# A change to a kernel

A Trainium2 kernel in raw Bass. Each change is traced through the code before it is run; then its result is given, and at the end why.

## The inputs

From the reference program:

~~~python
D_MODEL = 1024
BATCH = 1
SEQ = 256
DEPTH = 2
N_A_LAYERS = DEPTH // 2
N_B_LAYERS = DEPTH - N_A_LAYERS
EPS = 1e-6
PLE_DIM = 256
D_FF = ((8 * D_MODEL // 3 + 255) // 256) * 256
A_KEY_DIM = 128
A_HEADS = D_MODEL // A_KEY_DIM
A_VAL_DIM = D_MODEL // A_HEADS
A_WIDTH = A_HEADS * A_KEY_DIM
A_CHUNK = 64
B_HEADS = 16
B_NOPE = 128
B_ROPE = 64
B_VDIM = 128
B_Q_LORA = 512
B_KV_LORA = 256
Q_BLOCK = 128
ROPE_THETA = 10000.0
HEAD_DIM = 64
SB_HEADS = 8
MOBA_HEADS = 8
SB_WIDTH = SB_HEADS * HEAD_DIM
MOBA_WIDTH = MOBA_HEADS * HEAD_DIM
SB_Q_BLOCK = 128
MOBA_BLOCK = 256
MOBA_TOPK = 3
MOBA_Q_CHUNK = 128
ROPE_THETA_2 = 500000.0
ROPE_DIM = HEAD_DIM // 4
D_FF_2 = -(-8 * D_MODEL // (3 * 256)) * 256
DEEPNORM_ALPHA = (2 * DEPTH) ** 0.25
DEEPNORM_BETA = (8 * DEPTH) ** -0.25
LN_EPS = 1e-5
IN_COLS = 3 * SB_WIDTH + 3 * MOBA_WIDTH + 2 * D_MODEL
_drawn_inputs = setup_inputs
def setup_inputs(seed=0):
    out = dict(first_inputs(seed))
    for name, value in second_inputs(seed + 1).items():
        if name != "x":
            out[name + "_2"] = value
    return out
def setup_inputs(seed=0):
    import zlib
    import numpy as np
    out = dict(_drawn_inputs(seed))
    spreads = {}
    factors = {'a_out_gain': 5.269,
     'kv_norm_in': 8.0,
     'kv_latent_norm': 8.0,
     'b_q_norm': 8.0,
     'final_norm': 2.798}
    for name, (base, spread) in spreads.items():
        noise = np.random.default_rng([zlib.crc32(name.encode()), seed]).standard_normal(out[name].shape)
        drawn = base * np.exp(spread * noise) if base else spread * noise
        out[name] = __import__('jax').numpy.asarray(drawn.astype(out[name].dtype))
    for name, factor in factors.items():
        out[name] = (out[name] * factor).astype(out[name].dtype)
    return out
~~~

## The kernel

This version passes the check below. Parts that the changes do not touch are left out, as marked.

~~~python
from contextlib import ExitStack, contextmanager
import numpy as np
import concourse.bass as bass
from concourse import mybir
F32 = mybir.dt.float32
F32R = mybir.dt.float32r
I32 = mybir.dt.int32
U32 = mybir.dt.uint32
ALU = mybir.AluOpType
ACT = mybir.ActivationFunctionType
AX = mybir.AxisListType
P = 128
S = 256
TB = S // P
D = 1024
KD = D // P
# ... lines 17 to 37 left out
GAIN_ROWS = [("norm_gains", 64), ("kv_norm_in", 8), ("kv_latent_norm", 2), ("b_q_norm", 4),
             ("a_out_gain", 1), ("a_lb_logits", 16)]
# ... lines 40 to 56 left out
        at, w = CONST_AT[name]
# ... lines 58 to 182 left out
        self.sems, self.n, self.rate, self.i = sems, {k: -v for k, v in behind.items()}, None, None
# ... lines 184 to 190 left out
        before, unit, units = dict(self.n), self.n.get("unit", 0), rate.get("unit", 0)
# ... lines 192 to 199 left out
    def repeat(self, engine, body, start, end, peel_last=False):
        before = dict(self.n)
# ... lines 202 to 210 left out
        before = dict(self.n)
# ... lines 212 to 225 left out
sigmoids_ready q_ready forget_ready log_ready decay_in_ready decay_ready
level_in_ready level_done level_merged cross_done cross_ready o_done o_dev_ready o_gated
kn_ready v_ready qn_ready qr_raw_ready qr_rotated qr_ready scores_done max_ready exp_ready
kn_done out_gate_ready forget_done probs_ready probs_turned probsT0_ready probsT1_ready attn_done
# ... lines 230 to 232 left out
def build(nc, x, p, positions, norm_gains, a_lb_logits, a_out_gain, kv_norm_in, kv_latent_norm, b_q_norm,
          final_norm, ln_mix_g_2, ln_mix_b_2, ln_ffn_g_2, ln_ffn_b_2, weights, const, out, stop_after=None):
    ctx = ExitStack()
    with ctx:
# ... lines 237 to 281 left out
        wk = ctx.enter_context(nc.psum_tensor("wk", [P, 4, 512], F32))
        sems = {name: ctx.enter_context(nc.semaphore(name)) for name in SIGNALS}
# ... lines 284 to 287 left out
        def gcol(name, n=0):
            c = GAIN_AT[name] + n
            return gains[:, c:c + 1]
# ... lines 291 to 340 left out
        def is_at(h, k):
            return isinstance(h, int) and h == k
        block = ctx.enter_context(nc.Block())
        @block.sync
        def _(sp):
# ... lines 346 to 350 left out
                sem, value = at("lo_ready")
# ... lines 352 to 359 left out
            def mixer(heads):
                units(2)
                at.pipeline(sp, lambda h: units(2 * (not is_at(h, heads - 1)) + (not is_at(h, 0))), heads)
                unit()
            def setup():
                sp.dma_start(kc[:, :], const).then_inc(sems["const_landed"], 16)
                sp.dma_start(res[:, :, :], x[0].rearrange("(t p) d -> p t d", p=P)).then_inc(sems["x_landed"], 16)
                views = {"norm_gains": norm_gains.rearrange("l i (k d) -> (l i k) d", d=P),
# ... lines 368 to 370 left out
                         "a_out_gain": a_out_gain, "a_lb_logits": a_lb_logits.rearrange("l (k d) -> (l k) d", d=P)}
# ... lines 372 to 420 left out
        def _(pe):
            at = Follow(sems)
            def next_unit():
                slot = at.n.get("unit", 0) % RING
                at.n["unit"] = at.n.get("unit", 0) + 1
                pe.wait_ge(*at("hi_ready"))
                pe.wait_ge(*at("lo_ready"))
                return slot
# ... lines 429 to 434 left out
            def wt(slot, shape):
                k, n = shape
                return [t[:, slot, 0:k * n].rearrange("p (k n) -> p k n", k=k) for t in (w_hi, w_lo)]
            def done(ins):
                ins.then_inc(sems["unit_done"], 1)
# ... lines 440 to 451 left out
                            last = nc.tensor.transpose(wk[:, banks[b], f * S + tb * P:f * S + (tb + 1) * P],
                                                       src[:, tb, c:c + P], ident)
                    last.then_inc(sems["turned"], 1)
                pe.wait_ge(*at("features_hi", nf // 2))
                pe.wait_ge(*at("features_lo", nf // 2))
            def norm(name, n):
                turn(tok, KD, (0, 1, 2, 3))
            def turn_residual():
                turn(res, KD, (0, 1, 2, 3))
            def close(nk, first, slot=None):
                if slot is None:
                    slot = next_unit()
                w = wt(slot, (nk, D))
                for k in range(nk):
                    for tb in range(TB):
                        lhs = [t[:, k, tb * P:(tb + 1) * P] for t in (hT_hi, hT_lo)]
                        for half in range(2):
                            last = product(acc[:, 2 * tb + half, :], lhs,
                                           [t[:, k, half * 512:(half + 1) * 512] for t in w],
                                           start=first and k == 0, stop=True)
                done(last)
            def ffn(second, last=False):
                def half(k0):
                    slot = next_unit()
                    w = wt(slot, (4, 2 * FC))
                    for tb in range(TB):
                        for k in range(4):
                            ins = product(wk[:, tb, :], [t[:, k0 + k, tb * P:(tb + 1) * P] for t in (fT_hi, fT_lo)],
                                          [t[:, k, :] for t in w], start=k0 + k == 0, stop=k0 + k == KD - 1)
                        if tb:
                            done(ins)
                        elif k0:
                            ins.then_inc(sems["gate_up_done"], 1)
                def turn_hidden():
                    for f in range(2):
                        for tb in range(TB):
                            last = nc.tensor.transpose(wk[:, 2, f * S + tb * P:f * S + (tb + 1) * P],
                                                       hid[:, tb, f * P:(f + 1) * P], ident)
                    last.then_inc(sems["hidden_turned"], 1)
                def down(first):
                    pe.wait_ge(*at("hidden_hi"))
                    pe.wait_ge(*at("hidden_lo"))
                    close(2, first)
                def body(j):
                    pe.wait_ge(*at("hidden_ready", 2))
                    half(0)
                    turn_hidden()
                    half(4)
                    down(isinstance(j, int) and j == 1)
                half(0)
                half(4)
                at.repeat(pe, body, 1, NFF)
                pe.wait_ge(*at("hidden_ready", 2))
                turn_hidden()
                pe.wait_ge(*at("hidden_hi"))
                pe.wait_ge(*at("hidden_lo"))
                close(2, False)
            def hgrn():
                def feature_major(c):
                    for k in range(KD):
                        last = product(wk[:, 0, c * S:(c + 1) * S], [t[:, k, c * P:(c + 1) * P] for t in head_w[0]],
                                       [t[:, k, :] for t in (fT_hi, fT_lo)], start=k == 0, stop=k == KD - 1)
                    return last
                def token_major():
                    w = wt(next_unit(), (KD, 2 * P))
                    for tb in range(TB):
                        for k in range(KD):
                            last = product(wk[:, 1, tb * S:(tb + 1) * S],
                                           [t[:, k, tb * P:(tb + 1) * P] for t in (fT_hi, fT_lo)],
                                           [t[:, k, :] for t in w], start=k == 0, stop=k == KD - 1)
                    done(last)
                def level_scores(r):
                    for i in range(2):
                        n = 2 * r + i
                        for tb in range(TB):
                            c = slice(tb * P, (tb + 1) * P)
                            a, b = (k_sb[:, 0, c], q_sb[:, 0, c]) if n == 0 else \
                                (levels[:, n - 1, c], levels[:, n - 1, c])
                            last = whole(wk[:, 2 + r % 2, (2 * i + tb) * P:(2 * i + tb + 1) * P], a, b, True, True)
                    last.then_inc(sems["level_done"], 1)
# ... lines 532 to 537 stand in the diff
                        pe.wait_ge(*at("hidden_hi"))
                        pe.wait_ge(*at("hidden_lo"))
                    level_scores(1)
                    pe.wait_ge(*at("v_ready"))
# ... lines 542 to 552 stand in the diff
                    level_scores(3)
                    if not is_at(h, 0):
                        close(1, is_at(h, 1), closing)
                    if more:
                        pe.wait_ge(*at("sigmoids_ready", 2))
                        done(feature_major(0))
                    pe.wait_ge(*at("level_merged", 2))
                    pe.wait_ge(*at("cross_ready"))
                    whole(wk[:, 2, 0:P], at_sb[:, 0, :], v_sb[:, 0, 0:P], True, True)
                    whole(wk[:, 2, P:2 * P], at_sb[:, 1, :], v_sb[:, 1, 0:P], True, False)
                    whole(wk[:, 2, P:2 * P], cross[:, :], v_sb[:, 0, 0:P], False, True).then_inc(sems["o_done"], 1)
                    if more:
                        token_major()
                    pe.wait_ge(*at("o_gated", 2))
                    for tb in range(TB):
                        last = nc.tensor.transpose(wk[:, 3, tb * P:(tb + 1) * P], hid[:, tb, 0:P], ident)
                    last.then_inc(sems["hidden_turned"], 1)
                head_w[0] = wt(next_unit(), (KD, 2 * P))
                feature_major(1).then_inc(sems["forget_done"], 1)
                pe.wait_ge(*at("sigmoids_ready", 2))
                done(feature_major(0))
                token_major()
                at.pipeline(pe, body, A_HEADS)
                pe.wait_ge(*at("hidden_hi"))
                pe.wait_ge(*at("hidden_lo"))
                close(1, False)
            def ple(layer):
                if layer == 0:
                    pe.wait_ge(*at("p_landed", 32))
                for f in range(2):
                    for tb in range(TB):
                        last = nc.tensor.transpose(wk[:, 2, f * S + tb * P:f * S + (tb + 1) * P],
                                                   p_sb[:, layer, tb, f * P:(f + 1) * P], ident)
                last.then_inc(sems["p_turned"], 1)
                for c in range(4):
                    w = wt(next_unit(), (2, D))
                    for k in range(2):
                        for tb in range(TB):
                            for half in range(2):
                                last = product(acc[:, 2 * tb + half, :],
                                               [t[:, 2 * c + k, tb * P:(tb + 1) * P] for t in (fT_hi, fT_lo)],
                                               [t[:, k, half * 512:(half + 1) * 512] for t in w],
                                               start=c + k == 0, stop=c == 3 and k == 1)
                    done(last)
                pe.wait_ge(*at("p_hi"))
                pe.wait_ge(*at("p_lo"))
                w = wt(next_unit(), (2, D))
                for k in range(2):
                    for tb in range(TB):
                        for half in range(2):
                            last = product(wk[:, 2 * tb + half, :],
                                           [t[:, k, tb * P:(tb + 1) * P] for t in (pT_hi, pT_lo)],
                                           [t[:, k, half * 512:(half + 1) * 512] for t in w],
                                           start=k == 0, stop=k == 1)
                done(last)
            def latent():
                w = wt(next_unit(), (KD, B_KV))
                for tb in range(TB):
                    for k in range(KD):
                        last = product(wk[:, 0, tb * S:(tb + 1) * S],
                                       [t[:, k, tb * P:(tb + 1) * P] for t in (fT_hi, fT_lo)],
                                       [t[:, k, :] for t in w], start=k == 0, stop=k == KD - 1)
                done(last)
                w = wt(next_unit(), (KD, P))
                for k in range(KD):
                    last = product(wk[:, 1, 0:S], [t[:, k, :] for t in w],
                                   [t[:, k, :] for t in (fT_hi, fT_lo)], start=k == 0, stop=k == KD - 1)
                done(last)
                pe.wait_ge(*at("kr_raw_ready"))
                whole(wk[:, 1, S:2 * S], kcol("rotate_mla"), kr_raw[:, :], True, True).then_inc(sems["kr_rotated"], 1)
                turn(tok, 2, (2,))
                pe.wait_ge(*at("kr_ready"))
            def softmax_turn():
                pe.wait_ge(*at("probs_ready", 4))
                for h in range(2):
                    for dst, src in ((0, 0), (P, P), (2 * P, 2 * P)):
                        last = nc.tensor.transpose(wk[:, 2 + h, dst:dst + P], prob[:, h, src:src + P], ident)
                    last.then_inc(sems["probs_turned"], 1)
            def softmax_turned():
                pe.wait_ge(*at("probsT0_ready"))
                pe.wait_ge(*at("probsT1_ready"))
            def mla():
                for k0 in (0, 4):
                    w = wt(next_unit(), (4, B_Q))
# ... lines 637 to 642 left out
                def queries():
                    w = wt(next_unit(), (4, 384))
# ... lines 645 to 653 left out
                def keys():
                    w = wt(next_unit(), (2, 512))
# ... lines 656 to 670 left out
                def body(j):
                    more = not is_at(j, B_HEADS // 2 - 1)
                    pe.wait_ge(*at("kn_ready"))
                    if not is_at(j, 0):
# ... lines 675 to 683 left out
                    if not is_at(j, 0):
                        close(2, is_at(j, 1))
# ... lines 686 to 707 left out
            def branch(kind, layer):
                def queries_keys():
                    w = wt(next_unit(), (KD, 2 * P))
# ... lines 711 to 715 left out
                def values():
                    w = wt(next_unit(), (KD, P))
# ... lines 718 to 728 left out
                def close_before(j):
                    pe.wait_ge(*at("hidden_hi"))
                    pe.wait_ge(*at("hidden_lo"))
                    if kind == "moba" and is_at(j, 1):
                        pe.wait_ge(*at("branch_ready", 4))
                    close(1, is_at(j, 1))
                def body_sb(j):
                    more = not is_at(j, C_HEADS // 2 - 1)
# ... lines 737 to 741 left out
                    if not is_at(j, 0):
# ... lines 743 to 760 left out
                def body_moba(j):
                    more = not is_at(j, C_HEADS // 2 - 1)
# ... lines 763 to 769 left out
                    if not is_at(j, 0):
# ... lines 771 to 786 left out
            def merge(layer):
                for q in range(4):
# ... lines 789 to 791 left out
                    for k0 in (0, 4):
                        w = wt(next_unit(), (4, 512))
# ... lines 794 to 801 left out
                for c in range(4):
                    w = wt(next_unit(), (2, D))
# ... lines 804 to 816 left out
        def _(act):
# ... lines 818 to 842 left out
                act.activation(lower[:, 0:2, :], lower[:, 0:2, :], ACT.Exp).then_inc(sems["bounds_exp"], 1)
                act.wait_ge(*at("angle_ready"))
                act.activation(mla_sin[:, :], ang[:, 2, :], ACT.Sin).then_inc(sems["sin_ready"], 1)
                act.activation(mla_cos[:, :], ang[:, 3, :], ACT.Sin).then_inc(sems["sin_ready"], 1)
            def deviation(n, eps):
                act.wait_ge(*at("square_ready"))
                act.activation(stat[:, 2:2 + n], stat[:, 0:n], ACT.Sqrt, bias=eps_sb[:, eps:eps + 1])\
                    .then_inc(sems["deviation_ready"], 1)
            def turn(nf, banks, hi, name=None, c0=0):
                for b in range(nf // 2):
                    act.wait_ge(*at("turned"))
                    if name is None:
                        act.copy(hi[:, 2 * b:2 * b + 2, :], wk[:, banks[b], :].rearrange("p (f n) -> p f n", f=2))\
                            .then_inc(sems["features_hi"], 1)
                        continue
                    for f in range(2):
                        last = upper(hi[:, 2 * b + f, :], wk[:, banks[b], f * S:(f + 1) * S],
                                     gcol(name, c0 + 2 * b + f))
                    last.then_inc(sems["features_hi"], 1)
            def norm(name, c0):
                deviation(TB, 0)
                turn(KD, (0, 1, 2, 3), fT_hi, name, c0)
            def turn_residual():
                turn(KD, (0, 1, 2, 3), fT_hi)
            def layer_norm(n):
                deviation(TB, 1)
            def final_norm():
                deviation(TB, 0)
            def hidden(src, nk=2, scale=None):
                upper(hT_hi[:, 0:nk, :], src.rearrange("p (f n) -> p f n", f=nk), scale)\
                    .then_inc(sems["hidden_hi"], 1)
            def ffn(second, last=False):
                def gate():
                    act.wait_ge(*at("gate_up_done"))
                    act.activation(silu[:, 0, :], wk[:, 0, 0:FC], ACT.Silu).then_inc(sems["silu_ready"], 1)
                    unit_done()
                    act.activation(silu[:, 1, :], wk[:, 1, 0:FC], ACT.Silu).then_inc(sems["silu_ready"], 1)
                    split()
                def body(j):
                    unit_done()
                    act.wait_ge(*at("hidden_turned"))
                    hidden(wk[:, 2, :])
                    split()
                    gate()
                    unit_done()
                    split()
                unit_done()
                split()
                gate()
                at.repeat(act, body, 1, NFF, peel_last=True)
                act.wait_ge(*at("hidden_turned"))
                hidden(wk[:, 2, :])
                unit_done()
                split()
            def hgrn():
                def forget():
                    act.wait_ge(*at("forget_done"))
                    act.activation(f_sb[:, 0, :], wk[:, 0, S:2 * S], ACT.Sigmoid).then_inc(sems["sigmoids_ready"], 1)
                    act.activation(f_sb[:, 1, :], wk[:, 0, S:2 * S], ACT.Sigmoid, scale=-1.0)\
                        .then_inc(sems["sigmoids_ready"], 1)
                def logarithms():
                    act.wait_ge(*at("forget_ready"))
                    act.activation(lg_sb[:, :], f_sb[:, 0, :], ACT.Ln).then_inc(sems["log_ready"], 1)
                def queries():
                    unit_done()
                    act.activation(q_sb[:, 0, :], wk[:, 0, 0:S], ACT.Copy, scale=A_DIM ** -0.5)\
                        .then_inc(sems["q_ready"], 1)
                    split()
                def decays():
                    for n in range(0, LEVELS, 4):
                        act.wait_ge(*at("decay_in_ready"))
                        act.activation(levels[:, n:n + 4, :], levels[:, n:n + 4, :], ACT.Exp)\
                            .then_inc(sems["decay_ready"], 1)
                def inputs():
                    unit_done()
                    act.copy(v_sb[:, :, 0:P], wk[:, 1, :].rearrange("p (t n) -> p t n", t=TB)[:, :, 0:P])\
                        .then_inc(sems["v_ready"], 1)
                    split()
                def out_gates():
                    act.activation(sg_sb[:, :, 0:P], wk[:, 1, :].rearrange("p (t n) -> p t n", t=TB)[:, :, P:2 * P],
# ... lines 923 to 932 stand in the diff
                        split()
                    if more:
                        queries()
                    act.wait_ge(*at("o_done"))
                    for tb in range(TB):
                        last = act.activation(rot1[:, tb, 0:P], wk[:, 2, tb * P:(tb + 1) * P], ACT.Square,
                                              scale=A_DIM ** -0.5, accum_out=stat[:, tb:tb + 1])
                    seq(last)
                    seq(act.activation(stat[:, 2:4], stat[:, 0:2], ACT.Ln, bias=eps_sb[:, 0:1]))
                    act.activation(stat[:, 4:6], stat[:, 2:4], ACT.Exp, scale=-0.5)\
                        .then_inc(sems["o_dev_ready"], 1)
                    if more:
                        decays()
                        inputs()
                    act.wait_ge(*at("hidden_turned"))
                    hidden(wk[:, 3, 0:S], 1, gcol("a_out_gain"))
                    if more:
                        out_gates()
                forget()
                logarithms()
                queries()
                decays()
                inputs()
                out_gates()
                at.pipeline(act, body, A_HEADS)
                unit_done()
                split()
            def ple(layer):
                act.wait_ge(*at("p_turned"))
                act.copy(pT_hi[:, :, :], wk[:, 2, :].rearrange("p (f n) -> p f n", f=2)).then_inc(sems["p_hi"], 1)
                for c in range(4):
                    unit_done()
                    if c == 3:
                        for b in range(4):
                            act.activation(gate_sb[:, b // 2, (b % 2) * 512:(b % 2 + 1) * 512], acc[:, b, :],
                                           ACT.Sigmoid).then_inc(sems["ple_gate_ready"], 1)
                    split()
                unit_done()
                split()
            def latent():
                unit_done()
                split()
                unit_done()
                act.copy(kr_raw[:, :], wk[:, 1, 0:S]).then_inc(sems["kr_raw_ready"], 1)
                deviation(TB, 0)
                split()
                turn(2, (2,), cT_hi, "kv_latent_norm")
            def softmax(scale):
                act.wait_ge(*at("max_ready"))
                for h in range(2):
                    for seg, (a, b) in enumerate(((0, P), (P, SEG))):
                        c = 2 * seg + h
                        last = act.activation(prob[:, h, a:b], sc[:, h, a:b], ACT.Exp, bias=stat[:, 4 + c:5 + c],
                                              scale=scale, accum_out=stat[:, 8 + c:9 + c])
                last.then_inc(sems["exp_ready"], 1)
            def first_probs():
                act.wait_ge(*at("probs_turned"))
                act.copy(probT[:, 0, :], wk[:, 2, 0:SEG]).then_inc(sems["probsT0_ready"], 1)
                at("probs_turned")
            def mla():
                unit_done()
                split()
                unit_done()
                deviation(TB, 0)
                split()
                turn(4, (2, 3), fT_hi, "b_q_norm")
                def queries():
                    unit_done()
                    act.copy(qr_sb[:, :], wk[:, 1, 0:S]).then_inc(sems["qr_raw_ready"], 1)
                    act.copy(q_sb[:, :, :], wk[:, 0, :].rearrange("p (h n) -> p h n", h=2))\
                        .then_inc(sems["qn_ready"], 1)
                def keys():
                    act.wait_ge(*at("kn_done"))
                    act.copy(k_sb[:, :, :], wk[:, 0, :].rearrange("p (h n) -> p h n", h=2))\
                        .then_inc(sems["kn_ready"], 1)
                def body(j):
                    more = not is_at(j, B_HEADS // 2 - 1)
                    softmax((B_NOPE + B_ROPE) ** -0.5)
                    if not is_at(j, 0):
                        unit_done()
# ... lines 1013 to 1020 left out
                    hidden(wk[:, 2, :])
# ... lines 1022 to 1032 left out
            def branch(kind, layer):
# ... lines 1034 to 1044 left out
                def body_sb(j):
                    more = not is_at(j, C_HEADS // 2 - 1)
# ... lines 1047 to 1051 left out
                    if not is_at(j, 0):
# ... lines 1053 to 1063 left out
                    hidden(wk[:, 1, S:2 * S], 1)
                def body_moba(j):
                    more = not is_at(j, C_HEADS // 2 - 1)
                    softmax(scale)
                    if not is_at(j, 0):
# ... lines 1069 to 1078 left out
                    hidden(wk[:, 1, S:2 * S], 1)
# ... lines 1080 to 1117 left out
        def _(dve):
# ... lines 1119 to 1132 left out
                    .then_inc(sems["lo_ready"], 1)
# ... lines 1134 to 1192 left out
            def turn(nf, banks, hi, lo, name=None, c0=0):
                for b in range(nf // 2):
# ... lines 1195 to 1199 left out
                    for f in range(2):
                        last = lower_part(lo[:, 2 * b + f, :], wk[:, banks[b], f * S:(f + 1) * S],
                                          hi[:, 2 * b + f, :], gcol(name, c0 + 2 * b + f))
# ... lines 1203 to 1251 left out
            def hidden(src, nk=2, scale=None):
                dve.wait_ge(*at("hidden_hi"))
                lower_part(hT_lo[:, 0:nk, :], src.rearrange("p (f n) -> p f n", f=nk), hT_hi[:, 0:nk, :], scale)\
                    .then_inc(sems["hidden_lo"], 1)
            def ffn(second, last=False):
# ... lines 1257 to 1263 left out
                def body(j):
                    unit_done()
                    hidden(wk[:, 2, :])
# ... lines 1267 to 1271 left out
                split()
                gate()
                at.repeat(dve, body, 1, NFF, peel_last=True)
                hidden(wk[:, 2, :])
                unit_done()
                residual(second, 0.5)
                split()
            def hgrn():
                def halves(t, m):
                    v = t.rearrange("p (n a m) -> p n a m", a=2, m=m)
                    return v[:, :, 0, :], v[:, :, 1, :]
                def forget(h):
                    dve.wait_ge(*at("sigmoids_ready", 2))
                    one_minus = lower[:, 3, bass.ds(h, 1)]
                    seq(dve.tensor_scalar(f_sb[:, 0, :], f_sb[:, 0, :], one_minus, lower[:, 2, bass.ds(h, 1)],
                                          ALU.mult, ALU.add))
                    dve.tensor_scalar(f_sb[:, 0, :], f_sb[:, 0, :], LN_FLOOR, None, ALU.max)\
                        .then_inc(sems["forget_ready"], 1)
                    dve.tensor_scalar(k_sb[:, 0, :], f_sb[:, 1, :], one_minus, None, ALU.mult)
                def queries():
                    unit_done()
                    split()
                def decays():
                    dve.wait_ge(*at("log_ready"))
                    dve.tensor_tensor_scan(b64[:, :], kcol("restart"), lg_sb[:, :], 0.0, ALU.mult, ALU.add)
                    seq(dve.tensor_tensor_scan(b256[:, :], kcol("ones"), lg_sb[:, :], 0.0, ALU.mult, ALU.add))
                    for n in range(LEVELS):
                        m = 1 << n
                        first, second = halves((b64 if m < 64 else b256)[:, :], m)
                        e_first, e_second = halves(levels[:, n, :], m)
                        ref = first[:, :, m - 1:m].to_broadcast([P, S // (2 * m), m])
                        dve.tensor_tensor(e_first, ref, first, ALU.subtract)
                        last = dve.tensor_tensor(e_second, second, ref, ALU.subtract)
                        if n % 4 == 3:
                            last.then_inc(sems["decay_in_ready"], 1)
                def decayed():
                    dve.wait_ge(*at("q_ready"))
                    for n in range(LEVELS):
                        m = 1 << n
                        if n % 4 == 0:
                            dve.wait_ge(*at("decay_ready"))
                        e_first, e_second = halves(levels[:, n, :], m)
                        dve.tensor_tensor(e_first, e_first, halves(k_sb[:, 0, :], m)[0], ALU.mult)
                        last = dve.tensor_tensor(e_second, e_second, halves(q_sb[:, 0, :], m)[1], ALU.mult)
                    last.then_inc(sems["level_in_ready"], 1)
                def merge_scores(r):
                    dve.wait_ge(*at("level_done"))
                    for i in range(2):
                        n = 2 * r + i
                        mask = tile2(kcol("levels")[:, n * P:(n + 1) * P])
                        got = wk[:, 2 + r % 2, i * 2 * P:(i + 1) * 2 * P].rearrange("p (t n) -> p t n", t=TB)
                        if n == 0:
                            seq(dve.tensor_tensor(at_sb[:, :, :], got, mask, ALU.mult))
                            continue
                        dve.memset(eps_sb[:, 3:4], 0.0)
                        ins = dve.copy_predicated(at_sb[:, :, :], mask.bitcast(U32), got)
                        if i == 0:
                            seq(ins)
                        else:
                            ins.then_inc(sems["level_merged"], 1)
                            dve.wait_ge(*at("level_merged"))
                def body(h):
                    more = not is_at(h, A_HEADS - 1)
                    merge_scores(0)
                    merge_scores(1)
                    if more:
                        forget(h + 1)
                    merge_scores(2)
                    merge_scores(3)
                    if more:
                        decays()
                    if not is_at(h, 0):
                        unit_done()
                        split()
                    if more:
                        queries()
                    dve.wait_ge(*at("o_dev_ready"))
                    for tb in range(TB):
                        dve.scalar_tensor_tensor(hid[:, tb, 0:P], wk[:, 2, tb * P:(tb + 1) * P],
                                                 stat[:, 4 + tb:5 + tb], sg_sb[:, tb, 0:P], ALU.mult, ALU.mult)\
# ... lines 1352 to 1360 stand in the diff
                decayed()
                unit_done()
                split()
                at.pipeline(dve, body, A_HEADS)
                unit_done()
                split()
                residual(0)
            def ple(layer):
                dve.wait_ge(*at("p_hi"))
                lower_part(pT_lo[:, :, :], wk[:, 2, :].rearrange("p (f n) -> p f n", f=2), pT_hi[:, :, :])\
                    .then_inc(sems["p_lo"], 1)
                for c in range(4):
                    unit_done()
                    split()
                unit_done()
                dve.wait_ge(*at("ple_gate_ready", 4))
                for b in range(4):
                    g = gate_sb[:, b // 2, (b % 2) * 512:(b % 2 + 1) * 512]
                    last = dve.tensor_tensor(g, g, wk[:, b, :], ALU.mult)
                seq(last)
                for tb in range(TB):
                    last = dve.tensor_tensor(res[:, tb, :], res[:, tb, :], gate_sb[:, tb, :], ALU.add)
                seq(last)
                split()
            def latent():
                unit_done()
                split()
                unit_done()
                scaled(lambda tb: wk[:, 0, tb * S:(tb + 1) * S], B_KV, banks=True)
                dve.wait_ge(*at("sin_ready", 2))
                dve.wait_ge(*at("zeros_ready", 3))
                dve.wait_ge(*at("kr_raw_ready"))
                dve.tensor_tensor(rot1[:, 0, :], kr_raw[:, :], mla_cos[:, :], ALU.mult)
                dve.wait_ge(*at("kr_rotated"))
                seq(dve.tensor_tensor(rot1[:, 1, :], wk[:, 1, S:2 * S], mla_sin[:, :], ALU.mult))
                for h in range(2):
                    r = slice(h * B_ROPE, (h + 1) * B_ROPE)
                    last = dve.tensor_tensor(krz[r, h, :], rot1[r, 0, :], rot1[r, 1, :], ALU.add)
                last.then_inc(sems["kr_ready"], 1)
                turn(2, (2,), cT_hi, cT_lo, "kv_latent_norm")
                split()
            def softmax(scale):
                dve.wait_ge(*at("scores_done"))
                seq(dve.tensor_tensor(sc[:, :, :], wk[:, 2:4, 0:SEG], tile2(kcol("causal")), ALU.add))
                dve.tensor_reduce(stat[:, 0:2], sc[:, :, 0:P], AX.X, ALU.max)
                seq(dve.tensor_reduce(stat[:, 2:4], sc[:, :, P:SEG], AX.X, ALU.max))
                dve.tensor_scalar(stat[:, 4:8], stat[:, 0:4], -scale, None, ALU.mult).then_inc(sems["max_ready"], 1)
                dve.wait_ge(*at("exp_ready"))
                seq(dve.reciprocal(stat[:, 12:16], stat[:, 8:12]))
                for h in range(2):
                    for seg, (a, b) in enumerate(((0, P), (P, SEG))):
                        c = 12 + 2 * seg + h
                        dve.tensor_scalar(prob[:, h, a:b], prob[:, h, a:b], stat[:, c:c + 1], None, ALU.mult)\
                            .then_inc(sems["probs_ready"], 1)
            def second_probs():
                dve.wait_ge(*at("probs_turned", 2))
                dve.tensor_copy(probT[:, 1, :], wk[:, 3, 0:SEG]).then_inc(sems["probsT1_ready"], 1)
            def mla():
                unit_done()
                split()
                unit_done()
                scaled(lambda tb: wk[:, tb, :], B_Q, banks=True)
                split()
                turn(4, (2, 3), fT_hi, fT_lo, "b_q_norm")
                def rotate():
                    unit_done()
                    dve.wait_ge(*at("qr_raw_ready"))
                    dve.tensor_tensor(rot1[:, 0, :], qr_sb[:, :], mla_cos[:, :], ALU.mult)
                def rotated():
                    dve.wait_ge(*at("qr_rotated"))
                    seq(dve.tensor_tensor(rot1[:, 1, :], wk[:, 1, S:2 * S], mla_sin[:, :], ALU.mult))
                    dve.tensor_tensor(rot2[:, 0, :], rot1[:, 0, :], rot1[:, 1, :], ALU.add)\
                        .then_inc(sems["qr_ready"], 1)
                    split()
                def values():
                    unit_done()
                    dve.tensor_copy(v_sb[:, :, :], wk[:, 1, :].rearrange("p (t n) -> p t n", t=TB))\
                        .then_inc(sems["v_ready"], 1)
                    split()
                def body(j):
                    more = not is_at(j, B_HEADS // 2 - 1)
                    softmax((B_NOPE + B_ROPE) ** -0.5)
                    if not is_at(j, 0):
# ... lines 1444 to 1450 left out
                    hidden(wk[:, 2, :])
# ... lines 1452 to 1460 left out
            def branch(kind, layer):
# ... lines 1462 to 1467 left out
                def body_sb(j):
                    more = not is_at(j, C_HEADS // 2 - 1)
# ... lines 1470 to 1477 left out
                    if not is_at(j, 0):
# ... lines 1479 to 1491 left out
                    hidden(wk[:, 1, S:2 * S], 1)
# ... lines 1493 to 1510 left out
                def body_moba(j):
                    more = not is_at(j, C_HEADS // 2 - 1)
                    softmax(scale)
                    if not is_at(j, 0):
# ... lines 1515 to 1522 left out
                    hidden(wk[:, 1, S:2 * S], 1)
# ... lines 1524 to 1575 left out
_INS = ["x", "p", "positions", "norm_gains", "a_lb_logits", "a_out_gain", "kv_norm_in", "kv_latent_norm",
# ... lines 1577 to 1594 left out
~~~

## The check

Each version is built for the chip and then run in the instruction-level simulator with its race detector on. The run must end, and the outputs must be finite and agree with the reference within bounds. A version can fail by a data race, a semaphore race, a deadlock, NaN or inf, wrong values, a read of memory that it has not written, or a refusal by the build. The simulator fills memory that was never written with NaN and refuses most reads of bytes that still belong to an earlier tile. The race detector takes semaphore waits and drains, with what follows from them, as order. Queue order serves between TensorE's matmuls and transposes, except in the row-tile case below; on another engine it does not order a compute instruction's write after an earlier compute instruction's read, whatever the distance. It also counts as data races, when nothing orders them, two engines on one PSUM bank and 32-partition quadrant, reads included; two matmuls from different row tiles of one tiling mode into one bank and quadrant; and two Pool instructions in which different Q7 cores both read or both write the same 16 partitions, the cores being counted from each operand's start partition. A wait on an engine's compute instruction covers its earlier compute instructions. Most reads of SBUF or PSUM bytes last written under another tensor's name are refused, padding included.

## Change 1, to the kernel above

~~~diff
--- before.py
+++ after.py
@@ -532,6 +532,12 @@
                 head_w = [None]
                 def body(h):
                     more = not is_at(h, A_HEADS - 1)
+                    if not is_at(h, 0):
+                        closing = next_unit()
+                    if more:
+                        head_w[0] = wt(next_unit(), (KD, 2 * P))
+                        pe.wait_ge(*at("q_ready"))
+                        feature_major(1).then_inc(sems["forget_done"], 1)
                     pe.wait_ge(*at("level_in_ready"))
                     level_scores(0)
                     if not is_at(h, 0):
@@ -542,11 +548,6 @@
                     pe.wait_ge(*at("out_gate_ready"))
                     whole(wk[:, 1, 0:P], levels[:, 7, 0:P], levels[:, 7, P:S], True, True)\
                         .then_inc(sems["cross_done"], 1)
-                    if not is_at(h, 0):
-                        closing = next_unit()
-                    if more:
-                        head_w[0] = wt(next_unit(), (KD, 2 * P))
-                        feature_major(1).then_inc(sems["forget_done"], 1)
                     pe.wait_ge(*at("level_merged"))
                     level_scores(2)
                     pe.wait_ge(*at("level_merged"))
@@ -923,10 +924,11 @@
                                    ACT.Sigmoid).then_inc(sems["out_gate_ready"], 1)
                 def body(h):
                     more = not is_at(h, A_HEADS - 1)
+                    if more:
+                        forget()
                     act.wait_ge(*at("cross_done"))
                     act.copy(cross[:, :], wk[:, 1, 0:P]).then_inc(sems["cross_ready"], 1)
                     if more:
-                        forget()
                         logarithms()
                     if not is_at(h, 0):
                         unit_done()
@@ -1352,9 +1354,10 @@
                             .then_inc(sems["o_gated"], 1)
                     if more:
                         decayed()
+                    hidden(wk[:, 3, 0:S], 1, gcol("a_out_gain"))
+                    if more:
                         unit_done()
                         split()
-                    hidden(wk[:, 3, 0:S], 1, gcol("a_out_gain"))
                 forget(0)
                 queries()
                 decays()
~~~

### Trace

1. Hunks in order.
 - PE body top: `next_unit()` for `closing` and head weights, plus `feature_major(1)` (`wk` bank 0, columns 256:512, `forget_done`), move ahead of `level_in_ready`, behind a new wait on `q_ready`.
 - PE middle: the old copy goes; no wait leaves except those inside `next_unit`.
 - ACT body: `forget()` (reads bank 0, writes `f_sb`, `sigmoids_ready`) moves ahead of the `cross_done` wait.
 - DVE body: `hidden(wk[:, 3, 0:S], ...)` moves ahead of the last `unit_done(); split()`.

2. Count of `q_ready`. ACT increments once in the prologue `queries()` and once per body with `more`: 8 in all. PE waits 1 in body 0, 4 in body 3, 7 in body 6, and not in body 7. Each value is produced before ACT enters that body. Body 0 is peeled where `is_at` is true, and every trip 1 to 6 adds one wait and one increment. No printed PE line elsewhere waits on `q_ready`; the helper's lines are left out.

3. Can `feature_major(1)` meet a reader of bank 0? Readers are the sigmoids and `act.activation(q_sb[:, 0, :], wk[:, 0, 0:S], ...)`. PE took `sigmoids_ready` by 2 before the previous `feature_major(0)`, and the new wait covers the query copy. The Trainium skill makes any two engines on one bank and quadrant a collision, so that wait carries weight: it closes both halves. The later bank 0 write, `feature_major(0)`, still follows `sigmoids_ready`. ACT's `out_gates` may overlap, but in bank 1.

4. Does ACT's earlier `forget()` overwrite `f_sb` under a reader? The last DVE reader is the `k_sb` multiply, issued after `forget_ready` is raised, so that semaphore does not cover it. DVE then issues `decays()`, and ACT waits on `decay_in_ready` in `decays()` before the next body. That covers the multiply, in the prologue for body 0 and in body h-1 thereafter. ACT's own `Ln` read needs a chain too: `log_ready`, DVE scan, `decay_in_ready`, ACT. Ordered without `cross_done`.

5. Units and deadlock. Prologue uses u0, u1; body 0 uses u2 (head), u3 (token); body 1 uses u4 (closing), u5, u6; body 2 uses u7, u8, u9. The slot order is unchanged because `closing` still precedes head. `RING` is not printed; the old code held `closing` and head together, so two slots at least. At two, u4 is split after u2 is done and u5 after u3. ACT does these in body 0's `queries()` and `inputs()`, before its `hidden`. DVE does u4 in `queries()` and u5 in the final `split()`.

6. That final DVE split now follows `hidden`. Could PE wait on u5's `lo_ready` while DVE waits on PE? DVE needs `hidden_hi`, ACT needs `hidden_turned`, and PE raised that at the end of body 0. Nothing in that chain lies in PE's body 1. In trip 3 the same holds with u11 after u9. ACT's split precedes its `hidden`, so the DVE split has its high part. In body 7 there is no head unit; only `closing`, u22, is taken, split after u20 in body 6. No cycle.

7. ACT at body start: `forget()` waits on `forget_done`, which PE now issues before anything depending on this body's ACT work. PE's cross product then needs `out_gate_ready` from the previous body, already issued. ACT's delayed cross copy still precedes `cross_ready`, and PE waits on it before `token_major` writes bank 1.

8. The moved DVE `hidden`: bank 3 was written by the transposes, ACT's read precedes `hidden_hi`, and PE rewrites bank 3 in `level_scores(1)` only after `hidden_lo`. `hT_lo`'s previous reader is `close` of u4 in body 1; DVE waits on that unit earlier in the body. The `unit_done` after `hidden` still guards the slot its `split()` writes.

9. `k_sb` and `q_sb` writes: DVE `forget(h + 1)` stays behind merges 0 and 1, whose `level_done` covers PE's reads. ACT `queries()` still follows `feature_major(0)` of the body, issued after all level scores. `levels[:, 7]` is rewritten after merge 3, whose `level_done` follows the cross product on PE.

10. Weighing: no operand or shape changed, so build and values are unaffected by what is printed. The riskiest access is the early write of bank 0 against the query copy, closed by `pe.wait_ge(*at("q_ready"))`; the early `f_sb` write is closed by `decay_in_ready`. The remaining doubt is the unprinted `Follow` helper. The forecast is a pass.

Verdict before the run: it passes the check (chance of passing: 88 in 100).

### Result

The version passed the check.

## Why change 1 passed

A near version failed with a data race:

~~~text
PsumBankConflict: PSUM bank conflict (core 0): PE WRITE(wk) and the earlier Activation READ(wk) both use PSUM bank 4, partitions 0-31, and nothing orders them: the earlier instruction is Activation instruction #95 and engine PE is only synchronized with Activation instructions through #93.
Prior Instruction I-7337 : ACT Activation wait:S[unit_done]>=34 out=[dt.float32@q_sb_set:[[512, 128], [1, 256]]] in=[dt.float32@wk_set:[[2048, 128], [1, 256]], 0, 0.08838834764831845, 0] func=ActivationFunctionType.Copy  update:S[q_ready]++1
[cut]
~~~

From that version to this one:

~~~diff
--- before.py
+++ after.py
@@ -537,4 +537,5 @@
                     if more:
                         head_w[0] = wt(next_unit(), (KD, 2 * P))
+                        pe.wait_ge(*at("q_ready"))
                         feature_major(1).then_inc(sems["forget_done"], 1)
                     pe.wait_ge(*at("level_in_ready"))
~~~

The place most easily broken is PSUM bank 0 of `wk`. `feature_major(1)` now writes `wk[:, 0, S:2 * S]` at the head of the body, while ACT's `act.activation(q_sb[:, 0, :], wk[:, 0, 0:S], ACT.Copy, ...)` from the prologue may still be reading the other half of that bank. Disjoint columns do not help: the PSUM page and the message both count bank and quadrant.

The near version differs by one line, `pe.wait_ge(*at("q_ready"))`. Its message names PE WRITE(wk) against ACT I-7337, whose output is `q_sb_set`, whose scale is 0.0883 and whose update is `S[q_ready]++1`: exactly that copy. PE was synchronized only through ACT instruction #93 and the copy is #95; the two sigmoids, covered by `sigmoids_ready`, come earlier in ACT's order. The message numbers the bank 4, evidently counted over all of PSUM, with `wk` bank 0 there.

With the line, PE waits for the increment the copy itself carries. Before the change the head product stood after `level_in_ready`, which DVE raises only after its own `dve.wait_ge(*at("q_ready"))` in `decayed()`; that ordered the copy transitively.

On a chip. No chip run of this version is shown, and a pass in the simulator leaves that open.

The trace in hindsight. The forecast was right. Step 3 decided it: the sigmoids are covered by `sigmoids_ready`, the query copy by the new wait, and the near version's message confirms the second. Step 2's count holds: prologue plus seven bodies give 8 increments, against 7 waits in bodies 0 to 6. Step 4's `f_sb` chain through `decay_in_ready` holds on the printed lines. Step 5 rests partly on `RING`, `split()` and `unit_done()`, whose definitions are left out; its "two slots at least" is inferred. Steps 2 and 10 leave the `Follow` helper open; the pass settles that doubt, and the slot doubt, for the simulator only.

To carry over. When a TensorE write is moved ahead of a wait, check which reads of the same PSUM bank and quadrant, other columns included, that wait ordered through another engine, and whether a remaining wait covers each one.
